# A change to a kernel

A Trainium2 kernel in raw Bass. Each change is traced through the code before it is run; then its result is given, and at the end why.

## The inputs

From the reference program:

~~~python
D_MODEL = 1024
BATCH = 1
SEQ = 256
DEPTH = 1
DA_HEADS = 4
DA_HEAD_DIM = 64
DA_WIDTH = DA_HEADS * 2 * DA_HEAD_DIM
SB_HEADS = 8
SB_HEAD_DIM = 64
SB_WIDTH = SB_HEADS * SB_HEAD_DIM
ROPE_THETA = 10000.0
Q_BLOCK = 128
IN_SIZES = (DA_WIDTH, DA_WIDTH, DA_WIDTH, SB_WIDTH, SB_WIDTH, SB_WIDTH, D_MODEL, D_MODEL)
IN_WIDTH = 3 * DA_WIDTH + 3 * SB_WIDTH + 2 * D_MODEL
N_EXPERTS = 32
TOP_K = 4
D_FF = D_MODEL
SWIGLU_LIMIT = 7.0
SWIGLU_ALPHA = 1.702
MOE_BLOCK = 256
NORM_EPS = 1e-5
kernel_name = "hybrid_diffattn_stickbreak_moe"
_drawn_inputs = setup_inputs
def setup_inputs(seed: int = 0) -> dict:
    key = jax.random.key(seed)
    ks = jax.random.split(key, 24)
    f32 = jnp.float32
    L, D, E, F = DEPTH, D_MODEL, N_EXPERTS, D_FF
    def nrm(k, shape, scale):
        return jax.random.normal(k, shape, f32) * scale
    return {
        "x": nrm(ks[0], (BATCH, SEQ, D), 1.0),
        "norm_mix_g": 1.0 + nrm(ks[1], (L, D), 0.01),
        "w_in": nrm(ks[2], (L, D, IN_WIDTH), D ** -0.5),
        "lambda_q1": nrm(ks[3], (L, DA_HEAD_DIM), 0.1),
        "lambda_k1": nrm(ks[4], (L, DA_HEAD_DIM), 0.1),
        "lambda_q2": nrm(ks[5], (L, DA_HEAD_DIM), 0.1),
        "lambda_k2": nrm(ks[6], (L, DA_HEAD_DIM), 0.1),
        "da_subln_g": 1.0 + nrm(ks[7], (L, 2 * DA_HEAD_DIM), 0.01),
        "w_da_out": nrm(ks[8], (L, DA_WIDTH, D), DA_WIDTH ** -0.5),
        "w_sb_out": nrm(ks[9], (L, SB_WIDTH, D), SB_WIDTH ** -0.5),
        "w_o": nrm(ks[10], (L, D, D), D ** -0.5),
        "norm_ffn_g": 1.0 + nrm(ks[11], (L, D), 0.01),
        "w_router": nrm(ks[12], (L, D, E), D ** -0.5),
        "b_router": nrm(ks[13], (L, E), 0.01),
        "w_gate": nrm(ks[14], (L, E, D, F), D ** -0.5),
        "b_gate": nrm(ks[15], (L, E, F), 0.01),
        "w_up": nrm(ks[16], (L, E, D, F), D ** -0.5),
        "b_up": nrm(ks[17], (L, E, F), 0.01),
        "w_down": nrm(ks[18], (L, E, F, D), F ** -0.5),
        "b_down": nrm(ks[19], (L, E, D), 0.01),
        "norm_final_g": 1.0 + nrm(ks[20], (D,), 0.01),
    }
def setup_inputs(seed=0):
    import zlib
    import numpy as np
    out = dict(_drawn_inputs(seed))
    spreads = {}
    factors = {'lambda_q2': 25.781,
     'da_subln_g': 3.667,
     'b_gate': 21.592,
     'b_up': 31.649,
     'b_down': 51.857,
     'norm_final_g': 200.0,
     'norm_ffn_g': 3.603,
     'b_router': 2.703}
    for name, (base, spread) in spreads.items():
        noise = np.random.default_rng([zlib.crc32(name.encode()), seed]).standard_normal(out[name].shape)
        drawn = base * np.exp(spread * noise) if base else spread * noise
        out[name] = __import__('jax').numpy.asarray(drawn.astype(out[name].dtype))
    for name, factor in factors.items():
        out[name] = (out[name] * factor).astype(out[name].dtype)
    return out
~~~

## The kernel

This version passes the check below. Parts that the changes do not touch are left out, as marked.

~~~python
from contextlib import ExitStack
import numpy as np
import concourse.bass as bass
import concourse.mybir as mybir
from concourse.alu_op_type import AluOpType as ALU
F32 = mybir.dt.float32
BF16 = mybir.dt.bfloat16
I32 = mybir.dt.int32
ACT = mybir.ActivationFunctionType
AX = mybir.AxisListType
P = 128
T = 256
NT = T // P
D = 1024
KC = D // P
HD = 64
HEADS = 8
DA_HEADS = 4
W512 = 512
E = 32
FF = 1024
TOP_K = 4
SLOTS = T // 4
ROUNDS = T // SLOTS
PAIRS = E // 2
PAIRS_PER_ITER = 2
ITERS = PAIRS // PAIRS_PER_ITER
SLOTS_AT_ALL = 12
SLOT_COLS = 4096
HEAD_RING = 8
HEAD_LOADS = 14
# ... lines 32 to 37 stand in the diff
LAMBDA_INIT = 0.2
LIMIT = 7.0
# ... lines 40 to 43 left out
C_ID, C_ROPE, C_IOTA, C_TRI, C_ONE, C_MDA, C_MSB, C_KEEP = 0, 128, 640, 704, 832, 960, 1216, 1344
# ... lines 45 to 64 left out
    def __init__(self, engine, semaphore, base=0):
        self.engine, self.semaphore, self.base, self.n = engine, semaphore, base, 0
    def step(self, instruction):
        instruction.then_inc(self.semaphore, 1)
        self.n += 1
    def settle(self):
        self.engine.wait_ge(self.semaphore, self.base + self.n)
QB, KB, VB, QA, KA, VA, GA0, GA1, GB0, GB1 = range(10)
STEP_OF_SLOT = [QB, KB, VB, QA, KA, VA, GA0, GA1, GB0, GB1]
STEP_SLOT = {QB: 0, KB: 1, VB: 2, QA: 3, KA: 4, VA: 5, GA0: 6, GA1: 7, GB0: 8, GB1: 9}
STEP_COLS = {QA: 0, KA: 512, VA: 1024, QB: 1536, KB: 2048, VB: 2560, GA0: 3072, GA1: 3584, GB0: 4096, GB1: 4608}
DVE_STEPS_PER_ITER = 4
SC_PER_PAIR = 4
SC_AHEAD = SC_PER_PAIR - 1
# ... lines 79 to 85 stand in the diff
        def sb(name, cols, dt=F32):
            return ctx.enter_context(nc.sbuf_tensor(name, [P, cols], dt))
        def sem(name):
            return ctx.enter_context(nc.semaphore(name))
        ring = sb("ring", SLOTS_AT_ALL * SLOT_COLS)
        def whole(s):
            at = SLOT_OF.index(s)
            return ring[:, at * SLOT_COLS:(at + 1) * SLOT_COLS]
# ... lines 94 to 98 left out
        xT_r = sb("xT", D)
        g_r = sb("g", D)
        r_va = sb("region_va", D)
        def carve(region, start, cols):
            return region[:, start:start + cols]
        r_kv = carve(whole(8), 0, 2048)
# ... lines 105 to 107 left out
        r_w = carve(whole(9), 0, 3072)
        r_wt = carve(whole(9), 3072, 768)
        r_qa = carve(whole(10), 0, 2048)
        r_ka = carve(whole(10), 2048, 1024)
        r_o = carve(whole(10), 3072, 1024)
        r_a1 = carve(whole(11), 0, 2048)
        r_a2 = carve(whole(11), 2048, 2048)
        r_ob = xT_r[:, :]
        r_tb = g_r[:, :]
        ident = sb("ident", P)[:, :]
        iota = sb("iota", SLOTS)[:, :]
# ... lines 119 to 121 left out
        g_ffn = sb("g_ffn", KC)
        g_sub = sb("g_sub", 1)
        br = sb("br", E)
# ... lines 125 to 135 stand in the diff
        mixT = hT
        g_s = o_s = g_r[:, :]
        u_s = sg_s = r_va[:, :]
        qbT = r_a2[:, 0:1024].rearrange("p (c t) -> p c t", c=4)
        sga = r_a2[:, :].rearrange("p (c t) -> p c t", c=KC)
        hTr = [r[:, :].rearrange("p (c t) -> p c t", c=KC) for r in (xT_r, g_r)]
        xT = xT_r[:, :].rearrange("p (c s) -> p c s", c=KC)
# ... lines 143 to 165 left out
        ssq, table_junk, std, rstd = (small[:, 2 * k:2 * k + 2] for k in range(4))
# ... lines 167 to 172 left out
        c2 = small[:, 80:88].rearrange("p (h a) -> p h a", a=2)
        ossq, orstd = small[:, 88:96], small[:, 96:104]
# ... lines 175 to 180 stand in the diff
        gx = sb("gx", NT * E)[:, :].rearrange("p (a n) -> p a n", a=NT)
        rkx = sb("rkx", NT * NEXT)[:, :].rearrange("p (a n) -> p a n", a=NT)
        sel_r, gs_r, gT_r = sb("sel", NT * P), sb("gs", NT * P), sb("g_T", NT * P)
        s_sel = sel_r[:, :].rearrange("p (a s) -> p a s", a=NT)
# ... lines 185 to 196 left out
        sq_junk = r_va[:, 0:W512].bitcast(BF16)
        ones_row = sb("ones_row", E)[:, :]
        ps = ctx.enter_context(nc.psum_tensor("ps", [P, 8 * W512], F32))
        def bank(b, n=1):
            return ps[:, b * W512:(b + n) * W512]
        def pair_bank(q):
            return 2 * (q % 2)
# ... lines 204 to 211 stand in the diff
        ld_lam, ld_gsub, ld_router = sem("ld_lam"), sem("ld_gsub"), sem("ld_router")
        ld_bd4, ld_gfin, ld_bias, ld_bias3 = sem("ld_bd4"), sem("ld_gfin"), sem("ld_bias"), sem("ld_bias3")
        ld_gffn = sem("ld_gffn")
        stored = sem("stored")
# ... lines 216 to 218 left out
        squared, summed, sum_spread, rooted, hg_ready, h_ready = (sem(n) for n in (
            "squared", "summed", "sum_spread", "rooted", "hg_ready", "h_ready"))
        lam_dot, lam_exp = sem("lam_dot"), sem("lam_exp")
        step_done = sem("step_done")
# ... lines 223 to 230 left out
        yb_done, ya_done, mix_ready, wo_done, x1 = (sem(n) for n in ("yb_done", "ya_done", "mix_ready", "wo_done", "x1"))
        tx_done, hTr_dve, hTr_act, rt_done = (sem(n) for n in ("tx_done", "hTr_dve", "hTr_act", "rt_done"))
        std2_ready, neg_top, bias_ready, ex_ready, mask_ready, rk_done = (sem(n) for n in (
            "std2_ready", "neg_top", "bias_ready", "ex_ready", "mask_ready", "rk_done"))
        g4_ready, g4_done, gates_T_ready, rank_moved = (sem(n) for n in (
# ... lines 236 to 242 stand in the diff
            "ht_done", "hT_ready", "down_done", "o_ready", "sc_done", "y_added"))
        fin_std, fin_done, fin_done0, fin_g, fin_bias_ready = (sem(n) for n in (
# ... lines 245 to 254 stand in the diff
                    with engine.Fori(0, ITERS) as i:
                        body(i, r * ITERS + i)
            return rounds
# ... lines 258 to 269 stand in the diff
                sp_.dma_start(iota, const_d[:, C_IOTA:C_IOTA + SLOTS]).then_inc(ld_const, 16)
                sp_.dma_start(r_w[:, 2304:2304 + C_END - C_KEEP], const_d[:, C_KEEP:C_END]).then_inc(ld_const2, 16)
                for w, b in enumerate((b_gate, b_up)):
                    sp_.dma_start(braw[:, w, :], b.rearrange("e (q n) -> (e q) n", n=BQ)).then_inc(ld_bias, 16)
# ... lines 274 to 277 left out
            def later_loads():
                sp_.dma_start(br[:, :], b_router[0].partition_broadcast(P)).then_inc(ld_router, 16)
                sp_.dma_start(wr3, w_router.rearrange("(c p) e -> p c e", c=KC)).then_inc(ld_router, 16)
                sp_.wait_ge(bias_parts, 5)
                for k in range(3):
# ... lines 283 to 307 stand in the diff
                sp_.dma_start(whole(SLOT_OF[p]), experts_v[row][:, cols]
                              ).then_inc(unit_loaded[m] if odd else slot_loaded[SLOT_OF[p]], 16)
# ... lines 310 to 318 left out
            def load_iteration(i, it, closing=False):
                for q in range(PAIRS_PER_ITER):
                    if i is None and q == 0:
                        continue
# ... lines 323 to 329 stand in the diff
                        for p in (2 * m, 2 * m + 1):
                            sp_.wait_ge(load_used, n * LOADS_PER_PAIR + p + 1)
                            if n == PAIRS - 1 and p == LOADS_PER_PAIR - 1:
                                load_last(row)
                            else:
# ... lines 335 to 341 stand in the diff
            sp_.wait_ge(rt_done, 2)
            sp_.dma_start(bd4, b_down4).then_inc(ld_bd4, 16)
            load_iteration(None, 0)
            with sp_.Fori(1, ITERS - 1) as i:
# ... lines 346 to 352 stand in the diff
                    cols = slice(half * W512, (half + 1) * W512)
                    sp_.wait_ge((fin_done0, fin_done)[a], half + 1)
                    sp_.dma_start(out_d[a * P:(a + 1) * P, cols], x3[:, a, cols]).then_inc(stored, 16)
            sp_.wait_ge(stored, 16 * 2 * NT)
# ... lines 357 to 381 left out
        def _(act):
            own = Steps(act, act_own)
            act.dma_start(ident, const_d[:, C_ID:C_ID + P]).then_inc(ld_id, 16)
            def root(a, b):
                return nc.scalar.activation(std[:, a:b], ssq[:, a:b], ACT.Sqrt, scale=1.0 / D, bias=eps)
# ... lines 387 to 397 stand in the diff
                act.wait_ge(step_done, i + 1)
            def pair_banks(i):
                return ps[:, (i % 2) * 2 * W512:((i % 2) * 2 + 2) * W512]
            wait_step(KB)
# ... lines 402 to 465 left out
            def router_input(a, b):
                act.wait_ge(tx_done, 2 * a + b + 1)
                act.wait_ge(ld_router, 16 * 2)
                act.wait_ge(ld_gffn, 16)
                for c in range(4):
                    last = nc.scalar.activation(hTr[a][:, 4 * b + c, :], bank(4 + 2 * a + b)[:, c * P:(c + 1) * P],
                                                ACT.Copy, scale=g_ffn[:, 4 * b + c:4 * b + c + 1])
                last.then_inc(hTr_act, 1)
            act.wait_ge(x1, 1)
            nc.scalar.activation(sq_junk, x3[:, 0, :], ACT.Square, accum_out=ssq[:, 0:1]).then_inc(ssq2_ready, 1)
            act.wait_ge(ssq2_ready, 1)
            root(0, 1).then_inc(std2_ready, 1)
            router_input(0, 1)
            act.wait_ge(x1, 2)
# ... lines 480 to 490 stand in the diff
                act.wait_ge(neg_top, a + 1)
                nc.scalar.activation(ex[:, a, :], lg[:, a, :], ACT.Exp, bias=rt[:, 4 + a:5 + a]).then_inc(ex_ready, 1)
            act.wait_ge(g4_done, 1)
            nc.scalar.copy(gates_T, bank(5)[:, 0:P]).then_inc(gates_T_ready, 1)
            def expert_iteration(i, it):
                for q in range(PAIRS_PER_ITER):
                    n = it * PAIRS_PER_ITER + q
                    first, second = pair_bank(q), pair_bank(q + 1)
                    act.wait_ge(g_clipped, n + 1)
                    nc.scalar.activation(sg_s, g_s, ACT.Sigmoid, scale=ALPHA).then_inc(sig_ready, 1)
                    act.wait_ge(gt_done, n + 1)
                    nc.scalar.copy(g_T, bank(first)[:, 0:T]).then_inc(gt_ready, 1)
                    for b in range(2):
                        act.wait_ge(ht_done, n * 2 + b + 1)
                        nc.scalar.copy(hTm[:, 4 * b:4 * b + 4, :],
                                       bank(second + b).rearrange("p (c s) -> p c s", c=4)).then_inc(hT_ready, 1)
                    for b in range(2):
                        if b == 0:
                            act.wait_ge(down_done, n + 1)
                        else:
                            act.wait_ge(load_used, it * LOADS_PER_ITER + LOADS_PER_PAIR * (q + 2))
                        nc.scalar.copy(o_s[:, b * W512:(b + 1) * W512], bank(first + b)).then_inc(o_ready, 1)
# ... lines 513 to 527 left out
            for half in range(2):
                cols = slice(half * W512, (half + 1) * W512)
                act.wait_ge(fin_g, half + 1)
                nc.scalar.activation(x3[:, 0, cols], xg[:, cols], ACT.Copy,
                                     scale=rstd[:, 0:1]).then_inc(fin_done0, 1)
# ... lines 533 to 545 stand in the diff
            dve.wait_ge(hg_ready, KC)
            for b in range(2):
                nc.vector.tensor_tensor(hT[:, 4 * b:4 * b + 4, :], hg[:, 4 * b:4 * b + 4, :],
                                        inv_rms.unsqueeze(1).to_broadcast([P, 4, T]), ALU.mult).then_inc(h_ready, 1)
# ... lines 550 to 562 left out
            def wait_step(i):
                dve.wait_ge(step_done, i + 1)
# ... lines 565 to 571 stand in the diff
            dve.wait_ge(const_cast, 1)
# ... lines 573 to 683 left out
            def residual(a, halves):
                dve.wait_ge(ld_x[a], 16)
                for half in halves:
                    cols = slice(half * W512, (half + 1) * W512)
                    last = nc.vector.tensor_tensor(x3[:, a, cols], bank(2 * a + half), x3[:, a, cols], ALU.add)
                last.then_inc(x1, 1)
            def router_input(a, b):
                dve.wait_ge(tx_done, 2 * a + b + 1)
                dve.wait_ge(ld_router, 16 * 2)
                dve.wait_ge(ld_gffn, 16)
                nc.vector.tensor_tensor(hTr[a][:, 4 * b:4 * b + 4, :],
# ... lines 695 to 700 stand in the diff
                own.settle()
# ... lines 702 to 726 left out
            router_input(0, 0)
            inverse_root(0)
# ... lines 729 to 739 stand in the diff
            dve.wait_ge(rk_done, 1)
            own.step(nc.vector.scalar_tensor_tensor(
                out=rkx[:, :, 0:E], in0=bank(4)[:, 0:2 * E].rearrange("p (a e) -> p a e", a=NT), scalar=1.0,
                in1=mask, op0=ALU.add, op1=ALU.mult))
            own.settle()
# ... lines 745 to 756 stand in the diff
                    nc.vector.tensor_tensor(xT[:, 4 * b:4 * b + 4, :],
                                            bank(banks + b).rearrange("p (c s) -> p c s", c=4),
                                            g_ffn[:, 4 * b:4 * b + 4].unsqueeze(2).to_broadcast([P, 4, P]),
                                            ALU.mult).then_inc(xT_ready, 1)
# ... lines 761 to 780 left out
            own.settle()
            own.step(nc.vector.tensor_reduce(rt[:, 11:12], nrd, AX.X, ALU.add))
# ... lines 783 to 789 stand in the diff
                    pair = i * PAIRS_PER_ITER + q
                    first, second = pair_bank(q), pair_bank(q + 1)
                    dve.wait_ge(load_used, it * LOADS_PER_ITER + LOADS_PER_PAIR * (q + 1) + 4)
# ... lines 793 to 803 left out
                    dve.wait_ge(load_used, it * LOADS_PER_ITER + LOADS_PER_PAIR * (q + 1) + 8)
                    steps.step(nc.vector.tensor_scalar(u_s, bank(second, 2), LIMIT, -LIMIT, ALU.min, ALU.max))
# ... lines 806 to 820 stand in the diff
                    dve.wait_ge(sc_done, rounds * (SC_PER_PAIR * PAIRS) + 2 * a + half)
                    nc.vector.tensor_tensor(x3[:, a, cols], bank(Y_B + 2 * a + half), x3[:, a, cols],
                                            ALU.add).then_inc(y_added, 1)
# ... lines 824 to 832 left out
            for a in range(NT):
# ... lines 834 to 838 left out
                for half in range(2):
                    cols = slice(half * W512, (half + 1) * W512)
                    nc.vector.scalar_tensor_tensor(out=x3[:, a, cols], in0=x3[:, a, cols], scalar=rstd[:, a:a + 1],
                                                   in1=gfin[:, cols], op0=ALU.mult, op1=ALU.mult).then_inc(fin_done, 1)
        @block.tensor
# ... lines 844 to 860 stand in the diff
                        for c in range(KC):
# ... lines 862 to 883 stand in the diff
                    for c, rows, z in pair:
                        mm(z[:, 0:T], kbT[rows, c, 0:P], qbT[rows, c, :], start=True, stop=True)
# ... lines 886 to 893 left out
            def stick_values(g):
                pe.wait_ge(sb_a, g + 1)
                for hh in (0, 2):
                    pair = [(j, 4 * g + j, bank(4)[j % 2 * HD:(j % 2 + 1) * HD, (j // 2) * T:(j // 2 + 1) * T])
# ... lines 898 to 900 left out
                    for j, h, o in pair:
# ... lines 902 to 908 stand in the diff
            stick_scores(0)
# ... lines 910 to 995 left out
            def router_transposes(a, halves):
                for b in halves:
                    for c in range(4):
# ... lines 999 to 1009 stand in the diff
                pe.wait_ge(mix_ready, j // 2 + 1)
# ... lines 1011 to 1037 stand in the diff
            pe.wait_ge(mask_ready, 2)
            mm(r[:, E:2 * E], one_b[:, :], mask_b[:, 0, :], start=True, stop=False)
# ... lines 1040 to 1042 left out
            def gather(banks, chunks):
                for c in chunks:
                    for a in range(NT):
                        last = mm(bank(banks + c // 4)[:, (c % 4) * P:(c % 4 + 1) * P], x3[:, a, c * P:(c + 1) * P],
                                  s_sel[:, a, :], start=a == 0, stop=a == NT - 1)
                    if c % 4 == 3:
                        last.then_inc(gat_done, 1)
                return last
# ... lines 1051 to 1062 left out
            def expert_iteration(i, it, opening=False, closing=False):
                for q in range(PAIRS_PER_ITER):
                    n = it * PAIRS_PER_ITER + q
                    first_pair, last_pair = opening and q == 0, closing and q == PAIRS_PER_ITER - 1
# ... lines 1067 to 1075 stand in the diff
                            pe.wait_ge(unit_loaded[m // 2], (n + 1) * 16)
                        return whole(s).rearrange("p (c k n) -> p c k n", k=2, c=2)
# ... lines 1078 to 1100 left out
                    def transpose_gates():
                        pe.wait_ge(gs_ready, n + 1)
# ... lines 1103 to 1116 stand in the diff
                        for c in range(4 * b, 4 * b + 4):
# ... lines 1118 to 1124 stand in the diff
                            rows = slice(k * SLOTS, (k + 1) * SLOTS)
                            last = mm(bank(first + half)[rows, :], hTm[:, 2 * m + c, rows],
# ... lines 1127 to 1160 left out
            expert_iteration(0, 0, opening=True)
# ... lines 1162 to 1168 stand in the diff
def by_partition(w, cols):
    return np.ascontiguousarray(w[:, cols].reshape(-1, P, cols.stop - cols.start).transpose(1, 0, 2)).reshape(P, -1)
def head_weights(a):
    out = np.empty((HEAD_LOADS, P, SLOT_COLS), np.float32)
    for n, step in enumerate(STEP_OF_SLOT):
# ... lines 1174 to 1190 stand in the diff
        out[:, w] = a[name].reshape(PAIRS, 2, 2, 4, P, D).transpose(0, 2, 4, 3, 1, 5)
    return out.reshape(PAIRS * UNITS * P, 2 * SLOT_COLS)
def kernel(**inputs):
# ... lines 1194 to 1199 left out
    def give(name, array):
        array = np.ascontiguousarray(array)
# ... lines 1202 to 1208 stand in the diff
    give("w_router", a["w_router"])
# ... lines 1210 to 1222 left out
~~~

## The check

Each version is built for the chip and then run in the instruction-level simulator with its race detector on. The run must end, and the outputs must be finite and agree with the reference within bounds. A version can fail by a data race, a semaphore race, a deadlock, NaN or inf, wrong values, a read of memory that it has not written, or a refusal by the build. The simulator fills memory that was never written with NaN and refuses most reads of bytes that still belong to an earlier tile. The race detector takes semaphore waits and drains, with what follows from them, as order. Queue order serves between TensorE's matmuls and transposes, except in the row-tile case below; on another engine it does not order a compute instruction's write after an earlier compute instruction's read, whatever the distance. It also counts as data races, when nothing orders them, two engines on one PSUM bank and 32-partition quadrant, reads included; two matmuls from different row tiles of one tiling mode into one bank and quadrant; and two Pool instructions in which different Q7 cores both read or both write the same 16 partitions, the cores being counted from each operand's start partition. A wait on an engine's compute instruction covers its earlier compute instructions. Most reads of SBUF or PSUM bytes last written under another tensor's name are refused, padding included.

## Change 1, to the kernel above

~~~diff
--- before.py
+++ after.py
@@ -32,6 +32,7 @@
 LOADS_PER_PAIR = 12
 LOADS_PER_ITER = PAIRS_PER_ITER * LOADS_PER_PAIR
 ROWS2 = 2 * D
+FIRST_COLS = T + W512
 NEXT = E + 2
 BQ = FF // (P // E)
 NORM_EPS = 1e-5
@@ -79,7 +80,7 @@
 SLOT_OF = [6, 7, 0, 8, 1, 9, 2, 3, 10, 4, 5, 11]
 assert sorted(SLOT_OF) == list(range(SLOTS_AT_ALL))
 UNITS = LOADS_PER_PAIR // 2
-def build(nc, x_d, xT_d, lam_q1, lam_k1, lam_q2, lam_k2, subln_g, norm_ffn_g, w_router, b_router, b_gate, b_up,
+def build(nc, x_d, first_d, lam_q1, lam_k1, lam_q2, lam_k2, subln_g, norm_ffn_g, w_router, b_router, b_gate, b_up,
           b_down4, norm_final_g, head_d, experts_d, const_d, out_d):
     ctx = ExitStack()
     with ctx:
@@ -125,11 +126,16 @@
         bias3 = sb("bias3", 2 * D, BF16)[:, :].rearrange("p (w n) -> p w n", w=2)
         small = sb("small", 112)
         x3 = x_t[:, :].rearrange("p (a n) -> p a n", a=NT)
-        g_mix = carve(whole(10), 0, KC)
-        x_in = carve(whole(10), KC, 2048).rearrange("p (c t) -> p c t", c=KC)
-        ones = carve(r_ka, 512, P)
-        squares = r_a2[:, :]
-        sums, roots = carve(r_kv, 0, T), carve(r_kv, T, T)
+        assert SLOT_OF.index(4) == SLOT_OF.index(10) + 1
+        first = ring[:, SLOT_OF.index(10) * SLOT_COLS:SLOT_OF.index(10) * SLOT_COLS + KC + KC * FIRST_COLS]
+        g_mix = first[:, 0:KC]
+        first_c = first[:, KC:KC + KC * FIRST_COLS].rearrange("p (c n) -> p c n", c=KC)
+        x_in, w_first = first_c[:, :, 0:T], first_c[:, :, T:FIRST_COLS]
+        ones = carve(r_w, 2624, P)
+        squares = r_a2[:, :].rearrange("p (c t) -> p c t", c=KC)
+        pair_sums = [carve(r_kv, b * W512, W512) for b in range(2)]
+        sums = [carve(r_kv, 2 * W512 + b * T, T) for b in range(2)]
+        roots = carve(r_kv, 3 * W512, T)
         inv_rms = carve(r_wt, 512, T)
         hg = r_w[:, 0:2048].rearrange("p (c t) -> p c t", c=KC)
         hT = r_a1[:, :].rearrange("p (c t) -> p c t", c=KC)
@@ -175,6 +181,7 @@
         nrd = small[:, 104:108]
         eps = small[:, 108:109]
         ssq_half, root_bias = small[:, 109:110], small[:, 110:111]
+        ssq_third = small[:, 111:112]
         fin_ssq, fin_bias = ossq[:, 0:4], ossq[:, 4:6]
         fin_junk = r_va[:, :].bitcast(BF16)
         nr_i = sb("nr_i", 1, I32)
@@ -204,8 +211,7 @@
         Y_B = 4
         slot_loaded = [sem(f"slot_loaded{s}") for s in range(SLOTS_AT_ALL)]
         unit_loaded = [sem(f"unit_loaded{m}") for m in range(UNITS)]
-        first_cols, last_rows = [sem(f"first_cols{j}") for j in range(2)], sem("last_rows")
-        ld_xT = [sem(f"ld_xT{b}") for b in range(2)]
+        ld_first, last_rows = [sem(f"ld_first{c}") for c in range(KC)], sem("last_rows")
         load_used = sem("load_used")
         ld_x = [sem(f"ld_x{a}") for a in range(NT)]
         ld_id, ld_const, ld_const2 = sem("ld_id"), sem("ld_const"), sem("ld_const2")
@@ -236,7 +242,7 @@
             "g4_ready", "g4_done", "gates_T_ready", "rank_moved"))
         bias_parts, nr_ready, ssq1_ready, ssq2_ready = (sem(n) for n in (
             "bias_parts", "nr_ready", "ssq1_ready", "ssq2_ready"))
-        sel_ready, gat_done, xT_ready = (sem(n) for n in ("sel_ready", "gat_done", "xT_ready"))
+        sel_ready, oh_ready, gat_done, xT_ready = (sem(n) for n in ("sel_ready", "oh_ready", "gat_done", "xT_ready"))
         g_clipped, gs_ready, gt_done, gt_ready, sig_ready, act_ready = (sem(n) for n in (
             "g_clipped", "gs_ready", "gt_done", "gt_ready", "sig_ready", "act_ready"))
         ht_done, hT_ready, down_done, o_ready, sc_done, y_added = (sem(n) for n in (
@@ -245,10 +251,12 @@
             "fin_std", "fin_done", "fin_done0", "fin_g", "fin_bias_ready"))
         head_v = head_d.rearrange("(u p) n -> u p n", p=P)
         experts_v = experts_d.rearrange("(u p) n -> u p n", p=P)
-        def rounds_after_first(engine, body, before=None):
+        def rounds_after_first(engine, body, before=None, resume=None):
             engine.wait_ge(nr_ready, 1)
             rounds = engine.value_load(nr_i[0:1, 0:1], min_val=1, max_val=ROUNDS)
             with engine.If(rounds > 1):
+                if resume:
+                    resume()
                 with engine.Fori(1, rounds) as r:
                     if before:
                         before(r)
@@ -258,12 +266,11 @@
         block = ctx.enter_context(nc.Block())
         @block.sync
         def _(sp_):
-            def load_x_part(b):
-                lo, hi = (0, KC + 4 * T) if b == 0 else (KC + 4 * T, KC + KC * T)
-                sp_.dma_start(whole(10)[:, lo:hi], xT_d[:, lo:hi]).then_inc(ld_xT[b], 16)
-            def load_first(lo, hi, loaded):
-                cols = slice(lo * KC * P, hi * KC * P)
-                sp_.dma_start(whole(0)[:, cols], head_v[0][:, cols]).then_inc(loaded, 16)
+            def load_first():
+                for c in range(KC):
+                    lo = KC + c * FIRST_COLS if c else 0
+                    hi = KC + (c + 1) * FIRST_COLS
+                    sp_.dma_start(first[:, lo:hi], first_d[:, lo:hi]).then_inc(ld_first[c], 16)
             def small_loads():
                 sp_.dma_start(cst2, const_d[:, C_TRI:C_KEEP]).then_inc(ld_const, 16)
                 sp_.dma_start(rope_t, const_d[:, C_ROPE:C_ROPE + 2 * T]).then_inc(ld_const, 16)
@@ -283,25 +290,20 @@
                     for q in range(P // E):
                         sp_.dma_start(bias3[k * E:(k + 1) * E, :, q * BQ:(q + 1) * BQ],
                                       bpart[k][q:P:P // E, :, :]).then_inc(ld_bias3, 16)
-            for n in range(HEAD_LOADS):
+            load_first()
+            for n in (1, 2, 3, 5, 6, 7, 8, 4, *range(9, HEAD_LOADS)):
                 if n == 2:
                     small_loads()
-                if n == HEAD_RING:
-                    later_loads()
-                s = n % HEAD_RING
-                if n >= HEAD_RING:
-                    sp_.wait_ge(step_done, STEP_OF_SLOT[n - HEAD_RING] + 1)
-                if n == 5:
+                if n == 7:
                     for a in range(NT):
                         sp_.dma_start(x3[:, a, :], x_d[a * P:(a + 1) * P, :]).then_inc(ld_x[a], 16)
-                if n == 0:
-                    load_x_part(0)
-                    load_first(0, 1, first_cols[0])
-                    load_x_part(1)
-                    load_first(1, 2, first_cols[1])
-                    load_first(2, 4, slot_loaded[0])
-                else:
-                    sp_.dma_start(whole(s), head_v[n]).then_inc(slot_loaded[s], 16)
+                if n == 4:
+                    sp_.wait_ge(step_done, QB + 1)
+                if n == HEAD_RING + 1:
+                    later_loads()
+                if n > HEAD_RING:
+                    sp_.wait_ge(step_done, STEP_OF_SLOT[n - HEAD_RING] + 1)
+                sp_.dma_start(whole(n % HEAD_RING), head_v[n - 1]).then_inc(slot_loaded[n % HEAD_RING], 16)
             def load_half(row, p):
                 m, odd = divmod(p, 2)
                 cols = slice(odd * SLOT_COLS, (odd + 1) * SLOT_COLS)
@@ -323,7 +325,7 @@
                     n = it * PAIRS_PER_ITER + q
                     for m in range(UNITS):
                         row = ((0 if i is None else i) * PAIRS_PER_ITER + q) * UNITS + m
-                        if not closing:
+                        if not (closing or i is None):
                             sp_.wait_ge(load_used, n * LOADS_PER_PAIR + 2 * m + 2)
                             load_unit(row, m)
                             continue
@@ -335,7 +337,7 @@
                                 load_half(row, p)
             slot_free = {6: (step_done, GA0 + 1), 7: (step_done, GA1 + 1), 8: (da_read, HEADS), 9: (tro, 1),
                          0: (step_done, GB0 + 1), 1: (step_done, GB1 + 1), 2: (yb_done, 4), 3: (ya_done, 4),
-                         10: (mix_ready, 4), 4: (wo_done, 2), 5: (wo_done, 3), 11: (wo_done, 3)}
+                         10: (mix_ready, 4), 4: (wo_done, 2), 5: (wo_done, 4), 11: (wo_done, 4)}
             for p in range(LOADS_PER_PAIR):
                 sp_.wait_ge(*slot_free[SLOT_OF[p]])
                 load_half(p // 2, p)
@@ -346,7 +348,7 @@
                 load_iteration(i, i)
             load_iteration(ITERS - 1, ITERS - 1, closing=True)
             rounds = rounds_after_first(sp_, load_iteration)
-            sp_.wait_ge(gat_done, rounds * (2 * PAIRS) + 2)
+            sp_.wait_ge(ht_done, rounds * (2 * PAIRS))
             sp_.dma_start(gfin, norm_final_g.partition_broadcast(P)).then_inc(ld_gfin, 16)
             for a in range(NT):
                 for half in range(2):
@@ -387,11 +389,12 @@
             act.wait_ge(zeroed, 1)
             nc.scalar.activation(table_junk, ones_row[:, 0:2], ACT.Sqrt)
             for b in range(2):
-                act.wait_ge(ld_xT[b], 16)
-                nc.scalar.activation(squares[:, b * 4 * T:(b + 1) * 4 * T],
-                                     x_in[:, 4 * b:4 * b + 4, :], ACT.Square).then_inc(squared, 1)
+                for c in range(4 * b, 4 * b + 4):
+                    act.wait_ge(ld_first[c], 16)
+                nc.scalar.activation(squares[:, 4 * b:4 * b + 4, :], x_in[:, 4 * b:4 * b + 4, :],
+                                     ACT.Square).then_inc(squared, 1)
             act.wait_ge(sum_spread, 1)
-            nc.scalar.activation(roots, bank(4)[:, 0:T], ACT.Sqrt, scale=1.0 / D, bias=eps).then_inc(rooted, 1)
+            nc.scalar.activation(roots, bank(0)[:, 0:T], ACT.Sqrt, scale=1.0 / D, bias=eps).then_inc(rooted, 1)
             act.wait_ge(lam_dot, 2)
             nc.scalar.activation(lam4[:, 2:4], lam4[:, 0:2], ACT.Exp).then_inc(lam_exp, 1)
             def wait_step(i):
@@ -480,11 +483,13 @@
             nc.scalar.activation(sq_junk[:, 0:W512], x3[:, 1, 0:W512], ACT.Square,
                                  accum_out=ssq_half).then_inc(ssq2_ready, 1)
             router_input(1, 0)
-            act.wait_ge(x1, 3)
             act.wait_ge(ssq2_ready, 2)
-            nc.scalar.activation(sq_junk[:, 0:W512], x3[:, 1, W512:D], ACT.Square,
-                                 accum_out=ssq[:, 1:2]).then_inc(ssq2_ready, 1)
-            act.wait_ge(ssq2_ready, 3)
+            for k, total in enumerate((ssq_third, ssq[:, 1:2])):
+                act.wait_ge(x1, 3 + k)
+                act.wait_ge(ssq2_ready, 2 + k)
+                nc.scalar.activation(sq_junk[:, 0:T], x3[:, 1, W512 + k * T:W512 + (k + 1) * T], ACT.Square,
+                                     accum_out=total).then_inc(ssq2_ready, 1)
+            act.wait_ge(ssq2_ready, 4)
             act.wait_ge(bias_ready, 1)
             nc.scalar.activation(std[:, 1:2], ssq[:, 1:2], ACT.Sqrt, scale=1.0 / D, bias=root_bias).then_inc(std2_ready, 1)
             for a in range(NT):
@@ -533,13 +538,18 @@
         @block.vector
         def _(dve):
             own = Steps(dve, dve_own)
-            for c in range(KC):
-                if c % 4 == 0:
-                    dve.wait_ge(ld_xT[c // 4], 16)
-                nc.vector.tensor_scalar(hg[:, c, :], x_in[:, c, :], g_mix[:, c:c + 1], None,
-                                        ALU.mult).then_inc(hg_ready, 1)
-            dve.wait_ge(squared, 2)
-            nc.vector.tensor_reduce(sums, squares.rearrange("p (c t) -> p t c", c=KC), AX.X, ALU.add).then_inc(summed, 1)
+            for b in range(2):
+                for c in range(4 * b, 4 * b + 4):
+                    dve.wait_ge(ld_first[c], 16)
+                    nc.vector.tensor_scalar(hg[:, c, :], x_in[:, c, :], g_mix[:, c:c + 1], None,
+                                            ALU.mult).then_inc(hg_ready, 1)
+                dve.wait_ge(squared, b + 1)
+                own.step(nc.vector.tensor_tensor(pair_sums[b].rearrange("p (c t) -> p c t", c=2),
+                                                 squares[:, 4 * b:4 * b + 2, :], squares[:, 4 * b + 2:4 * b + 4, :],
+                                                 ALU.add))
+                own.settle()
+                nc.vector.tensor_tensor(sums[b], pair_sums[b][:, 0:T], pair_sums[b][:, T:2 * T],
+                                        ALU.add).then_inc(summed, 1)
             dve.wait_ge(rooted, 1)
             own.step(nc.vector.reciprocal(inv_rms, roots))
             own.settle()
@@ -565,7 +575,7 @@
             def pair_banks(i):
                 return ps[:, (i % 2) * 2 * W512:((i % 2) * 2 + 2) * W512]
             wait_step(QB)
-            nc.vector.scalar_tensor_tensor(out=qbT, in0=pair_banks(QB).rearrange("p (c t) -> p c t", c=4),
+            nc.vector.scalar_tensor_tensor(out=qbT, in0=bank(4, 4).rearrange("p (j n) -> p j n", j=4)[:, :, 0:T],
                                            scalar=Q_SCALE, in1=inv_rms.unsqueeze(1).to_broadcast([P, 4, T]),
                                            op0=ALU.mult, op1=ALU.mult).then_inc(evac[QB], 1)
             dve.wait_ge(ld_const, 16 * 3)
@@ -695,6 +705,18 @@
                                         bank(4 + 2 * a + b).rearrange("p (c t) -> p c t", c=4),
                                         g_ffn[:, 4 * b:4 * b + 4].unsqueeze(2).to_broadcast([P, 4, P]),
                                         ALU.mult).then_inc(hTr_dve, 1)
+            def router_input_quarter(k):
+                c = 4 + 2 * k
+                dve.wait_ge(tx_done, 4 + k)
+                nc.vector.tensor_tensor(hTr[1][:, c:c + 2, :],
+                                        bank(7)[:, 2 * k * P:2 * (k + 1) * P].rearrange("p (c t) -> p c t", c=2),
+                                        g_ffn[:, c:c + 2].unsqueeze(2).to_broadcast([P, 2, P]),
+                                        ALU.mult).then_inc(hTr_dve, 1)
+            def residual_quarter(k):
+                dve.wait_ge(wo_done, 3 + k)
+                cols = slice(W512 + k * T, W512 + (k + 1) * T)
+                nc.vector.tensor_tensor(x3[:, 1, cols], bank(3 - k)[:, 0:T], x3[:, 1, cols],
+                                        ALU.add).then_inc(x1, 1)
             def inverse_root(a):
                 dve.wait_ge(std2_ready, a + 1)
                 own.step(nc.vector.reciprocal(rstd[:, a:a + 1], std[:, a:a + 1]))
@@ -729,11 +751,15 @@
             dve.wait_ge(wo_done, 2)
             residual(1, (0,))
             choose(0)
-            dve.wait_ge(ssq2_ready, 2)
-            nc.vector.tensor_scalar(root_bias, ssq_half, 1.0 / D, NORM_EPS, ALU.mult, ALU.add).then_inc(bias_ready, 1)
-            dve.wait_ge(wo_done, 3)
-            residual(1, (1,))
-            router_input(1, 1)
+            residual_quarter(0)
+            router_input_quarter(0)
+            dve.wait_ge(ssq2_ready, 3)
+            own.step(nc.vector.tensor_tensor(root_bias, ssq_half, ssq_third, ALU.add))
+            own.settle()
+            own.step(nc.vector.tensor_scalar(root_bias, root_bias, 1.0 / D, NORM_EPS, ALU.mult, ALU.add))
+            nc.vector.engine_nop().then_inc(bias_ready, 1)
+            residual_quarter(1)
+            router_input_quarter(1)
             inverse_root(1)
             choose(1)
             own.settle()
@@ -745,12 +771,14 @@
             def select(q, pair):
                 for k in range(2):
                     for a in range(NT):
-                        nc.vector.tensor_scalar(s_sel[:, a, k * SLOTS:(k + 1) * SLOTS], iota,
-                                                rkx[:, a, bass.ds(pair * 2 + k, 1)], rstd[:, a:a + 1], ALU.is_equal,
-                                                ALU.mult)
+                        last = nc.vector.tensor_scalar(s_sel[:, a, k * SLOTS:(k + 1) * SLOTS], iota,
+                                                       rkx[:, a, bass.ds(pair * 2 + k, 1)], rstd[:, a:a + 1],
+                                                       ALU.is_equal, ALU.mult)
+                last.then_inc(sel_ready, 1)
+                for k in range(2):
                     last = nc.vector.tensor_copy(oh[q][0:3 * E, k * SLOTS:(k + 1) * SLOTS],
                                                  e3_b[0:3 * E, bass.ds(pair * 2 + k, 1)].to_broadcast([3 * E, SLOTS]))
-                last.then_inc(sel_ready, 1)
+                last.then_inc(oh_ready, 1)
             def gathered(n_value, banks):
                 for b in range(2):
                     dve.wait_ge(gat_done, n_value * 2 - 1 + b)
@@ -783,7 +811,7 @@
             own.settle()
             nc.vector.tensor_copy(nr_i[:, :], rt[:, 11:12]).then_inc(nr_ready, 1)
             base = own.n
-            def expert_iteration(i, it):
+            def expert_iteration(i, it, closing=False):
                 steps = Steps(dve, dve_own, it * DVE_STEPS_PER_ITER + base)
                 for q in range(PAIRS_PER_ITER):
                     n = it * PAIRS_PER_ITER + q
@@ -806,15 +834,18 @@
                     steps.settle()
                     nc.vector.scalar_tensor_tensor(out=g_s, in0=u_s, scalar=1.0, in1=g_s, op0=ALU.add,
                                                    op1=ALU.mult).then_inc(act_ready, 1)
-                    gathered(n + 2, first)
+                    if not (closing and q == PAIRS_PER_ITER - 1):
+                        gathered(n + 2, first)
                 assert steps.n == DVE_STEPS_PER_ITER
-            with dve.Fori(0, ITERS) as i:
+            with dve.Fori(0, ITERS - 1) as i:
                 expert_iteration(i, i)
+            expert_iteration(ITERS - 1, ITERS - 1, closing=True)
             def next_round(r):
                 nc.vector.tensor_scalar(rkx, rkx, -float(SLOTS), None, ALU.add).then_inc(rank_moved, 1)
                 dve.wait_ge(rank_moved, r)
                 nc.vector.tensor_scalar(rt[:, 12:13], rkx[:, 0, 0:1], 0.0, None, ALU.mult)
-            rounds = rounds_after_first(dve, expert_iteration, next_round)
+            rounds = rounds_after_first(dve, expert_iteration, next_round,
+                                        resume=lambda: gathered(PAIRS + 1, pair_bank(1)))
             def add_experts(a):
                 for half in range(2):
                     cols = slice(half * W512, (half + 1) * W512)
@@ -844,17 +875,13 @@
         def _(pe):
             mm = nc.tensor.matmul
             def wait_slot(n):
-                pe.wait_ge(slot_loaded[n % HEAD_RING], 16 * (n // HEAD_RING + 1))
+                pe.wait_ge(slot_loaded[n % HEAD_RING], 16 * (n // HEAD_RING + (1 if n % HEAD_RING else 0)))
             def project(i, halfway=None):
                 n = STEP_SLOT[i]
-                if n:
-                    wait_slot(n)
-                if i == KB:
-                    pe.wait_ge(h_ready, 2)
+                wait_slot(n)
                 if i >= 2:
                     pe.wait_ge(evac[i - 2], 1)
                 w = slot(n % HEAD_RING, KC, W512)
-                w0 = whole(0).rearrange("p (j c n) -> p j c n", j=4, c=KC)
                 b = (i % 2) * 2
                 if i in (VB, VA):
                     for a in range(NT):
@@ -862,22 +889,30 @@
                             last = mm(bank(b + a), hT[:, c, a * P:(a + 1) * P], w[:, c, :], start=c == 0, stop=c == KC - 1)
                 else:
                     for j in range(4):
-                        if i == QB and j < 3:
-                            pe.wait_ge((*first_cols, slot_loaded[0])[j], 16)
                         if halfway and j == 2:
                             halfway()
                         for c in range(KC):
-                            if i == QB and j == 0:
-                                pe.wait_ge(hg_ready, c + 1)
-                            wj = w0[:, j, c, :] if i == QB else w[:, c, j * P:(j + 1) * P]
-                            h = hg[:, c, :] if i == QB else hT[:, c, :]
+                            if i == KB and j == 0 and c % 4 == 0:
+                                pe.wait_ge(h_ready, c // 4 + 1)
+                            wj, h = w[:, c, j * P:(j + 1) * P], hT[:, c, :]
                             last = mm(bank(b + j // 2)[:, (j % 2) * T:(j % 2 + 1) * T], wj, h, start=c == 0,
                                       stop=c == KC - 1)
                 last.then_inc(step_done, 1)
             def spread_sum():
-                pe.wait_ge(summed, 1)
                 pe.wait_ge(zeroed, 1)
-                mm(bank(4)[:, 0:T], ones, sums, start=True, stop=True).then_inc(sum_spread, 1)
+                for b in range(2):
+                    pe.wait_ge(summed, b + 1)
+                    last = mm(bank(0)[:, 0:T], ones, sums[b], start=b == 0, stop=b == 1)
+                last.then_inc(sum_spread, 1)
+            def project_first():
+                for c in range(KC):
+                    if c == KC - 2:
+                        spread_sum()
+                    pe.wait_ge(hg_ready, c + 1)
+                    for j in range(4):
+                        last = mm(bank(4 + j)[:, 0:T], w_first[:, c, j * P:(j + 1) * P], hg[:, c, :], start=c == 0,
+                                  stop=c == KC - 1)
+                last.then_inc(step_done, 1)
             def stick_scores(g):
                 for hh in (0, 2):
                     pair = [(2 * g + hh // 2, slice(j * HD, (j + 1) * HD), bank(4 + hh + j)) for j in range(2)]
@@ -902,7 +937,7 @@
                         last = mm(o[:, P:T], vb3[:, 1, h * HD:(h + 1) * HD], zb[:, j, T:BLOCKS], start=False,
                                   stop=True)
                 last.then_inc(sb_o, 1)
-            project(QB, halfway=spread_sum)
+            project_first()
             project(KB)
             project(VB)
             pe.wait_ge(evac[KB], 1)
@@ -999,11 +1034,17 @@
                         lo = (4 * b + c) * P
                         last = nc.tensor.transpose(bank(4 + 2 * a + b)[:, c * P:(c + 1) * P], x3[:, a, lo:lo + P], ident)
                     last.then_inc(tx_done, 1)
-            def router_logits(a, halves):
-                for c in (4 * b + c for b in halves for c in range(4)):
+            def router_logits(a, chunks):
+                for c in chunks:
                     last = mm(bank(a)[:, 0:E], hTr[a][:, c, :], wr3[:, c, :], start=c == 0, stop=c == KC - 1)
-                if 1 in halves:
+                if chunks[-1] == KC - 1:
                     last.then_inc(rt_done, 1)
+            def router_transposes_quarter(k):
+                pe.wait_ge(x1, 3 + k)
+                for c in (2 * k, 2 * k + 1):
+                    last = nc.tensor.transpose(bank(7)[:, c * P:(c + 1) * P], x3[:, 1, W512 + c * P:W512 + (c + 1) * P],
+                                               ident)
+                last.then_inc(tx_done, 1)
             def out_weights(j, half):
                 return slot((12 + half) % HEAD_RING, KC, W512)[:, j, :]
             for j in range(KC):
@@ -1011,27 +1052,38 @@
                 for half in range(2):
                     last = mm(bank(half), mixT[:, j, 0:P], out_weights(j, half), start=j == 0, stop=j == KC - 1)
             last.then_inc(wo_done, 1)
-            for half in range(2):
-                for j in range(KC):
-                    last = mm(bank(2 + half), mixT[:, j, P:T], out_weights(j, half), start=j == 0, stop=j == KC - 1)
-                    if (half, j) == (0, 2):
-                        pe.wait_ge(x1, 1)
-                        router_transposes(0, (0, 1))
-                    if (half, j) == (0, 6):
-                        pe.wait_ge(hTr_dve, 1)
-                        pe.wait_ge(hTr_act, 1)
-                        router_logits(0, (0, 1))
-                    if (half, j) == (1, 1):
-                        pe.wait_ge(x1, 2)
-                        router_transposes(1, (0,))
-                    if (half, j) == (1, 5):
-                        pe.wait_ge(hTr_act, 2)
-                        router_logits(1, (0,))
-                last.then_inc(wo_done, 1)
-            pe.wait_ge(x1, 3)
-            router_transposes(1, (1,))
-            pe.wait_ge(hTr_dve, 2)
-            router_logits(1, (1,))
+            def second_tokens(j, b, half, lo, hi):
+                return mm(bank(b)[:, 0:hi - lo], mixT[:, j, P:T], out_weights(j, half)[:, lo:hi], start=j == 0,
+                          stop=j == KC - 1)
+            for j in range(KC):
+                last = second_tokens(j, 2, 0, 0, W512)
+                if j == 2:
+                    pe.wait_ge(x1, 1)
+                    router_transposes(0, (0, 1))
+                if j == 6:
+                    pe.wait_ge(hTr_dve, 1)
+                    pe.wait_ge(hTr_act, 1)
+                    router_logits(0, range(KC))
+            last.then_inc(wo_done, 1)
+            for j in range(KC):
+                last = second_tokens(j, 3, 1, 0, T)
+                if j == 3:
+                    pe.wait_ge(x1, 2)
+                    router_transposes(1, (0,))
+            last.then_inc(wo_done, 1)
+            for j in range(KC):
+                last = second_tokens(j, 2, 1, T, W512)
+                if j == 3:
+                    router_transposes_quarter(0)
+                    pe.wait_ge(hTr_act, 2)
+                    router_logits(1, range(4))
+                if j == 6:
+                    pe.wait_ge(hTr_dve, 2)
+                    router_logits(1, range(4, 6))
+            last.then_inc(wo_done, 1)
+            router_transposes_quarter(1)
+            pe.wait_ge(hTr_dve, 3)
+            router_logits(1, range(6, KC))
             r = bank(4)
             pe.wait_ge(mask_ready, 1)
             mm(r[:, 0:E], su_b[:, :], mask_b[:, 0, :], start=True, stop=True).then_inc(load_used, LOADS_PER_PAIR)
@@ -1067,9 +1119,9 @@
                     first, second = pair_bank(q), pair_bank(q + 1)
                     def loaded(m):
                         s = SLOT_OF[m]
-                        if m % 2 == 0 and (first_pair or closing):
-                            before = len(range(s, HEAD_LOADS, HEAD_RING)) if s < HEAD_RING else 0
-                            pe.wait_ge(slot_loaded[s], (before + (1 if first_pair else 2 + q)) * 16)
+                        if m % 2 == 0 and (opening or closing):
+                            before = len(range(s or HEAD_RING, HEAD_LOADS, HEAD_RING)) if s < HEAD_RING else 0
+                            pe.wait_ge(slot_loaded[s], (before + (1 if opening else 3) + q) * 16)
                         elif last_pair and m == LOADS_PER_PAIR - 1:
                             pe.wait_ge(last_rows, 16)
                         else:
@@ -1103,14 +1155,14 @@
                         for a in range(NT):
                             last = nc.tensor.transpose(bank(first)[:, a * P:(a + 1) * P], gs[:, a, :], ident)
                         last.then_inc(gt_done, 1)
-                    pe.wait_ge(sel_ready, n + 1)
+                    pe.wait_ge(oh_ready, n + 1)
                     def gather_next():
                         pe.wait_ge(sel_ready, n + 2)
                         gather(first, range(KC))
                     gate_or_up(0, first)
                     gate_or_up(1, second)
                     pe.wait_ge(gt_ready, n + 1)
-                    if q == 1:
+                    if q == 1 and not last_pair:
                         gather_next()
                     pe.wait_ge(act_ready, n + 1)
                     for b in range(2):
@@ -1118,7 +1170,7 @@
                             last = nc.tensor.transpose(bank(second + b)[:, (c % 4) * P:(c % 4 + 1) * P],
                                                        g_s[:, c * P:(c + 1) * P], ident)
                         last.then_inc(ht_done, 1)
-                    if q == 1:
+                    if q == 1 and not last_pair:
                         pe.wait_ge(xT_ready, n * 2 + 4)
                     def down(w, m, half, c):
                         for k in range(2):
@@ -1162,7 +1214,10 @@
             with pe.Fori(1, ITERS - 1) as i:
                 expert_iteration(i, i)
             expert_iteration(ITERS - 1, ITERS - 1, closing=True)
-            rounds_after_first(pe, expert_iteration)
+            def gather_again():
+                pe.wait_ge(sel_ready, PAIRS + 1)
+                gather(pair_bank(1), range(KC))
+            rounds_after_first(pe, expert_iteration, resume=gather_again)
 def rotary_columns():
     return np.arange(W512).reshape(2, 4, 2, HD // 2).transpose(0, 2, 1, 3).reshape(W512)
 _PLAIN = ["lambda_q1", "lambda_k1", "lambda_q2", "lambda_k2", "da_subln_g"]
@@ -1174,17 +1229,18 @@
         c0 = STEP_COLS[step]
         if step in (QA, KA):
             out[n] = by_partition(a["w_in"][:, c0 + rotary_columns()], slice(0, W512))
-        elif step == QB:
-            for j in range(4):
-                cols = slice(c0 + j * P, c0 + (j + 1) * P)
-                out[n][:, j * KC * P:(j + 1) * KC * P] = by_partition(a["w_in"], cols)
-        else:
+        elif step != QB:
             out[n] = by_partition(a["w_in"], slice(c0, c0 + W512))
     out[10] = by_partition(a["w_sb_out"], slice(0, D))
     out[11] = by_partition(a["w_da_out"], slice(0, D))
     for half in range(2):
         out[12 + half] = by_partition(a["w_o"], slice(half * W512, (half + 1) * W512))
-    return out.reshape(HEAD_LOADS * P, SLOT_COLS)
+    return out[1:].reshape((HEAD_LOADS - 1) * P, SLOT_COLS)
+def first_operands(a):
+    x_cols = by_partition(a["x"].reshape(T, D).T, slice(0, T)).reshape(P, KC, T)
+    w_cols = by_partition(a["w_in"], slice(STEP_COLS[QB], STEP_COLS[QB] + W512)).reshape(P, KC, W512)
+    gains = a["norm_mix_g"].reshape(KC, P).T
+    return np.concatenate([gains, np.concatenate([x_cols, w_cols], 2).reshape(P, KC * FIRST_COLS)], 1)
 def expert_weights(a):
     out = np.empty((PAIRS, 3, 2, P, 4, 2, D), np.float32)
     for w, name in enumerate(("w_gate", "w_up", "w_down")):
@@ -1202,7 +1258,7 @@
         arrays[f"in_{name}"] = array
         args.append(nc.dram_tensor(f"in_{name}", array.shape, mybir.dt.from_np(array.dtype), kind="ExternalInput").ap())
     give("x", a["x"])
-    give("xT", np.concatenate([a["norm_mix_g"].reshape(KC, P).T, by_partition(a["x"].reshape(T, D).T, slice(0, T))], 1))
+    give("first", first_operands(a))
     for name in _PLAIN:
         give(name, a[name][None])
     give("norm_ffn_g", a["norm_ffn_g"].reshape(KC, P).T)
~~~

### Trace

1. Hunks in order.
- `FIRST_COLS` = 768; `first_d` replaces `xT_d`.
- `first` covers 6152 columns over slots 10 and 4; `ones`, `sums` and `roots` move, and `pair_sums` is new.
- New: `ssq_third`, `ld_first[0..7]`, `oh_ready`, and a `resume` hook.
- SP: load order changed, slot 0 loaded once, pair 1 loaded by halves, `slot_free`, `gfin` waits on `ht_done`.
- ACT: squares wait `ld_first` by chunk, root from bank 0, last sum of squares in quarters.
- DVE: pairwise sums, QB evacuated from banks 4-7, quarter residuals, `engine_nop`, split `select`, closing iteration.
- PE: `wait_slot`, `project_first`, `w_o` tail in banks 2, 3, 2, `loaded`, last gather skipped.
- Host packing.

2. `first` against slot 4. `SLOT_OF.index(10)` = 8 and `index(4)` = 9, so the assert holds. `first` takes 6152 − 4096 = 2056 columns of slot 4. Can the n = 4 load overwrite live operands?
- It follows `sp_.wait_ge(step_done, QB + 1)`, raised by the last matmul of `project_first`.
- PE has by then waited `hg_ready` 8, which covers DVE's `x_in` reads.
- At c = 6 it waited `summed` 2, which follows `squared` 2, covering ACT's reads.
All three readers are covered. PE's read of `w_first[:, c]` follows `hg_ready` c+1, which follows `ld_first[c]`. `g_mix` arrives with chunk 0. Other early users of slot 10 columns 2056-4095 would be in lines left out.

3. Scratch space. `pair_sums` 0-1023, `sums` 1024-1535 and `roots` 1536-1791 fit in the 2048 columns of `r_kv`. `own.settle()` separates the pair sum from its read. `qbT` overwrites `squares` after `wait_step(QB)`, which follows `summed` 2. `ones` is `r_w` 2624-2751; the constant load starts at 2304 with width `C_END - C_KEEP`, and `C_END` is left out.

4. Early PSUM. QB has four groups, one each in banks 4-7, each with `start=c == 0`. The sum group is in bank 0, so its `start` clears no bits of theirs. ACT reads bank 0 while PE writes 4-7. KB has b = 2, banks 2-3, with `h_ready` 1 at c = 0 and 2 at c = 4. VB rewrites bank 0 after `evac[QB]`, which follows `rooted`. The same wait precedes `stick_scores` on banks 4-7.

5. Slot counts. Slot 0 gets only n = 8; `wait_slot(8)` = 16·(1+0) = 16. `wait_slot(9)` = 32, from n = 1 and 9. Slot 4: n = 4, then n = 12 after step KA. `before` is 1 for s = 0, 2 for s = 1, 1 for s = 6, 0 for s = 10. Pairs 0, 1, 14 and 15 load by halves, giving before+1 to before+4. `(1 if opening else 3) + q` gives 1, 2, 3, 4, which agrees. Pair 1's load waits `load_used` 12+p+1, raised after PE's wait on that slot, so no two increments of one slot semaphore are in flight. `head_v[n - 1]` matches `out[1:]`.

6. The `w_o` tail. `wo_done`: 1 for banks 0-1, 2 for bank 2, 3 for bank 3, 4 for bank 2 again.
- Is bank 2 rewritten under DVE's read? `pe.wait_ge(x1, 2)` at j = 3 of the bank 3 loop precedes the rewrite, and `x1` 2 is that read.
- `residual_quarter(0)` reads bank 3 at `wo_done` 3 for columns 512-767; quarter 1 reads bank 2 at 4 for 768-1023. Both match `lo:hi`.
- `tx_done`: 1, 2, 3 (bank 6), 4 and 5 (bank 7). The second bank 7 write follows `pe.wait_ge(hTr_dve, 2)`, DVE's read of the first.
- The bank 1 logits group starts once, at c = 0, and `rt_done` 2 fires on c = 7.
- Slot 4 is last read at `wo_done` 2; slots 5 and 11 at 4, as `slot_free` now has it.

7. Any cycle in the tail? DVE raises `x1` 3 after `wo_done` 3; PE raises `tx_done` 4; DVE raises `hTr_dve` 2, then waits `ssq2_ready` 3. ACT raises that after `x1` 3 and after `router_input(1, 0)`, which needs only `tx_done` 3. PE then raises `wo_done` 4, DVE `x1` 4, ACT `ssq2_ready` 4. Every wait has an earlier producer. The `sq_junk` rewrites wait `ssq2_ready` 2 + k, and `ld_x[1]` was waited in `residual(1, (0,))`.

8. `root_bias`. The add follows `ssq2_ready` 3 and is settled. The in-place `tensor_scalar` carries `dve_own`; `bias_ready` rides on `nc.vector.engine_nop()` with no settle between. Can ACT's `bias=root_bias` read run early? The Trainium skill, "PSUM — Partial Sum Buffer", warns that an increment on a trailing sequencer nop is no completion signal. The Trainium skill, "VectorE: DVE Perf Modes", separates that `NOP` from an `ENGINE_NOP`, which reaches the engine. The check takes a wait on an engine's compute instruction as covering its earlier compute instructions, so `act.wait_ge(bias_ready, 1)` orders the write for the detector. The value is (half + third)/D + eps, added to `ssq[:, 1:2]`/D, which is the full sum. The unsettled step is counted in `own.n` and absorbed by the settle in `inverse_root(1)`.

9. Split `select`. The gather needs only `s_sel` (`sel_ready`); the `oh` copies come later and PE waits `oh_ready` n+1. Each semaphore rises once per call.

10. Removed last gather and its waits.
- `xT_ready` n·2+4 guarded bank `first` against DVE's read of the gather, which is gone. `gt_ready` and `act_ready` still cover the bank's other readers before `down`.
- `gathered(17)` also ordered the last `select`'s reads of `rstd` and `rkx` before later DVE writes. The call to `select` is left out; the printed end of the body, from `steps.settle()` on, holds no such call, and that settle covers earlier DVE work.
- With more than one round, `gather_again` raises `gat_done` to 33 and 34, and `gathered(PAIRS + 1, ...)` waits 33 and 34 on banks 2-3, ahead of `next_round`. The scatter's waits on ACT's copies from those banks are left out.
- `ht_done` reaches 32 per round and stands later in PE order than the old gather, so the `gfin` load loses no cover.

11. Weighing. No printed line gives a fault that is certain or possible: counts, banks and waits agree. The riskiest new access is ACT's read of `root_bias`, closed by `nc.vector.engine_nop().then_inc(bias_ready, 1)` with `act.wait_ge(bias_ready, 1)`; a data race would be the failure if that instruction were not counted as covering the write. Next come the placement of `ones` and the unseen users of slot 10. The version is expected to pass.

Verdict before the run: it passes the check (chance of passing: 62 in 100).

### Result

The version passed the check. It also gave the right result on a Trainium2 chip.

## Why change 1 passed

A near version failed with a data race:

~~~text
PsumBankConflict: PSUM bank conflict (core 0): DVE READ(ps) and the earlier PE WRITE(ps) both use PSUM bank 3, partitions 0-31, and nothing orders them: the earlier instruction is PE instruction #522 and engine DVE is only synchronized with PE instructions through #518.
Prior Instruction I-2307 :  PE Matmult out=[dt.float32@ps_set+1792:[[4096, 128], [1, 256]]] in=[dt.float32@ring_set+42752:[[49152, 128], [1, 256]], dt.float32@ring_set+45952:[[49152, 128], [1, 128]]] start_tensor_calc=False stop_tensor_calc=False tile_size=(128, 128) tile_position=(0, 0) 
[cut]
~~~

From that version to this one:

~~~diff
--- before.py
+++ after.py
@@ -716,5 +716,5 @@
                 dve.wait_ge(wo_done, 3 + k)
                 cols = slice(W512 + k * T, W512 + (k + 1) * T)
-                nc.vector.tensor_tensor(x3[:, 1, cols], bank(3)[:, k * T:(k + 1) * T], x3[:, 1, cols],
+                nc.vector.tensor_tensor(x3[:, 1, cols], bank(3 - k)[:, 0:T], x3[:, 1, cols],
                                         ALU.add).then_inc(x1, 1)
             def inverse_root(a):
@@ -1053,9 +1053,9 @@
                     last = mm(bank(half), mixT[:, j, 0:P], out_weights(j, half), start=j == 0, stop=j == KC - 1)
             last.then_inc(wo_done, 1)
-            def second_tokens(j, half, lo, hi):
-                return mm(bank(2 + half)[:, lo:hi], mixT[:, j, P:T], out_weights(j, half)[:, lo:hi], start=j == 0,
+            def second_tokens(j, b, half, lo, hi):
+                return mm(bank(b)[:, 0:hi - lo], mixT[:, j, P:T], out_weights(j, half)[:, lo:hi], start=j == 0,
                           stop=j == KC - 1)
             for j in range(KC):
-                last = second_tokens(j, 0, 0, W512)
+                last = second_tokens(j, 2, 0, 0, W512)
                 if j == 2:
                     pe.wait_ge(x1, 1)
@@ -1067,5 +1067,5 @@
             last.then_inc(wo_done, 1)
             for j in range(KC):
-                last = second_tokens(j, 1, 0, T)
+                last = second_tokens(j, 3, 1, 0, T)
                 if j == 3:
                     pe.wait_ge(x1, 2)
@@ -1073,5 +1073,5 @@
             last.then_inc(wo_done, 1)
             for j in range(KC):
-                last = second_tokens(j, 1, T, W512)
+                last = second_tokens(j, 2, 1, T, W512)
                 if j == 3:
                     router_transposes_quarter(0)
~~~

The weakest place is the last `w_o` projection, split into two quarters so that DVE can add the first while PE computes the second. The rule comes from the check and from the Trainium skill, "PSUM — Partial Sum Buffer": two engines on one bank and 32-partition quadrant collide even at disjoint columns.

The near version kept both quarters in bank 3: `mm(bank(2 + half)[:, lo:hi], ...)` and `bank(3)[:, k * T:(k + 1) * T]`. `residual_quarter(0)` waits only `wo_done` 3, so DVE read columns 0-255 while PE went on to write columns 256-511. The message's write at `ps_set+1792` is 3·512 + 256, 256 columns wide, which is that second quarter; its operand at `ring_set+42752` is 10·4096 + 3·512 + 256, slot 5 at j = 3, the fourth matmul after `wo_done` 3. The message has DVE synchronized through #518, four instructions before #522, which matches the wait in `residual_quarter(0)`; `residual_quarter(1)` waits `wo_done` 4 and is ordered after that write. The earlier kernel wrote the whole bank in one group and read it after `wo_done` 3.

This version sends the second quarter to bank 2 with `second_tokens(j, 2, 1, T, W512)` and reads `bank(3 - k)[:, 0:T]`. After `wo_done` 3 the printed tail writes bank 2 while DVE reads bank 3; its writes to banks 7 and 1 follow `pe.wait_ge(x1, 3 + k)`, which covers that read. The reuse of bank 2 is ordered by `pe.wait_ge(x1, 2)` at j = 3 of the bank 3 loop, which follows DVE's read in `residual(1, (0,))`.

The trace in hindsight. Step 6 decided it: it listed banks 2, 3, 2 against `wo_done` 2, 3, 4 and closed the rewrite of bank 2 with `pe.wait_ge(x1, 2)`. It did not ask why the quarters need separate banks, and step 11 ranked `root_bias` above this place.



Steps 2, 3 and 10 rested on left-out lines; step 5 assumed unseen `load_used` increments, and step 4 assumed `Q_SCALE` evacuation follows `rooted` through DVE order, which is printed. The pass settles these doubts for this input: `ones`, slot 10, and `engine_nop` covering the `root_bias` write for the detector. Whether the `resume` path for more than one round ran is not shown.

To carry over. When a matmul output is split so that DVE or ACT reads one piece while PE writes the next, check that the pieces lie in different PSUM banks or quadrants, since disjoint columns do not suffice. Check also that a bank taken for the later piece has a wait on its previous reader.
